# Transformer layer with sparse attention, gated delta rule and squared-ReLU MLP

A Trainium2 kernel in Tile, and a series of changes to it. Each change is traced through the code, then its result is given.

The kernel runs one transformer layer on 256 tokens. Weight units of 2,048 columns (640 in `sm`) arrive in `raw` tiles over the sync queue, are split into high and low float32r parts six blocks ahead, and feed one GEMM block per trip of the main loop. When a sum is complete, its evacuation starts as a Python generator in `tasks`, and `step_tasks` advances each generator to its next `yield`, so delta-rule heads (`gdn`), compression and attention are interleaved with the GEMM blocks in code order. Temporaries come from tagged slots: `page` tiles in `pa1`, `pagea` tiles in `pa2`, PSUM tiles under `side`, `gemm` and `cmp`. Under `tc.manual_schedule()` the code fixes the order, Tile adds the semaphore waits for data and slots, and a `yield` only decides where an instruction is emitted.

## The inputs

The reference program's inputs, by name, type and shape:

~~~text
x: float32 [1, 256, 2048]
rel_table: float32 [32, 8]
ln1_w: float32 [1, 2048]
w_in: float32 [1, 2048, 10792]
cmp_pe_k: float32 [1, 32, 128]
cmp_pe_v: float32 [1, 32, 128]
cmp_w1_k: float32 [1, 4096, 256]
cmp_w2_k: float32 [1, 256, 128]
cmp_w1_v: float32 [1, 4096, 256]
cmp_w2_v: float32 [1, 256, 128]
conv_w: float32 [1, 4, 3072]
a_log: float32 [1, 8]
dt_bias: float32 [1, 8]
gdn_norm_w: float32 [1, 128]
w_pa: float32 [1, 1024, 2048]
w_pb: float32 [1, 1024, 2048]
w_o: float32 [1, 2048, 2048]
ln2_w: float32 [1, 2048]
w_up: float32 [1, 2048, 8192]
w_down: float32 [1, 8192, 2048]
ln_f_w: float32 [2048]
~~~

## The kernel

This version passes the check below.

~~~python
import math
from contextlib import ExitStack
import numpy as np
import concourse.bass as bass
import concourse.tile as tile
from concourse import mybir
import concourse._compat as _compat
def _warn_once_fixed(msg, *args, **kwargs):
    kwargs.pop("level", None)
_compat.warn_once_per_call_stack = _warn_once_fixed
_compat.log.warn_once_per_call_stack = _warn_once_fixed
F32 = mybir.dt.float32
FR = mybir.dt.float32r
BF = mybir.dt.bfloat16
AF = mybir.ActivationFunctionType
OP = mybir.AluOpType
AX = mybir.AxisListType
T = 256
D = 2048
KD = D // 128
H = 8
HD = 128
EPS = 1e-6
NEG = -1e30
NCMP = 15
LOOK = 6
NRAW = 6
VEC_LN, VEC_CONV, VEC_NORM, VEC_ADT, VEC_PE, VEC_W2 = 0, 48, 144, 145, 161, 225
NVEC = 737
SCALE = HD ** -0.5
class Unit:
    def __init__(self, src, gemm, evac=None, cols=2048, prep=None):
        self.src, self.gemm, self.evac, self.cols, self.prep = src, gemm, evac or {}, cols, prep
def build(tc, xt, lnv, vecs, rel, onehot, win, wsm, wc, wpab, wo, wup, wdn, out):
    nc = tc.nc
    ctx = ExitStack()
    V, S, G, PE = nc.vector, nc.scalar, nc.gpsimd, nc.tensor
    cst = ctx.enter_context(tc.tile_pool(name="cst", bufs=1))
    dram = ctx.enter_context(tc.tile_pool(name="dr", bufs=1, space=bass.MemoryType.DRAM))
    stream = ctx.enter_context(tc.tile_pool(name="stream", bufs=1))
    tmp = ctx.enter_context(tc.tile_pool(name="tmp", bufs=1))
    hold = ctx.enter_context(tc.tile_pool(name="hold", bufs=1))
    psum = ctx.enter_context(tc.tile_pool(name="psum", bufs=1, space=bass.MemoryType.PSUM))
    ctx.enter_context(tc.manual_schedule())
    def sideps(name="sp"):
        return psum.tile([128, 512], F32, name=name, tag="side", bufs=4)
    def gps(name="gp"):
        return psum.tile([128, 512], F32, name=name, tag="gemm", bufs=3)
    def act(o, i, f, **kw):
        return S.activation(o, i, f, **kw)
    raws = {}
    units = []
    blocks = []
    def load(u, q, n=2):
        un = units[u]
        w = un.cols // 4
        if q % 2 == 0:
            raws[u, q // 2] = stream.tile([128, 2 * w], F32, name="raw", tag="raw", bufs=NRAW)
        o = (q % 2) * w
        nc.sync.dma_start(out=raws[u, q // 2][:, o:o + n * w], in_=un.src[:, q * w:(q + n) * w])
    whs, wls = {}, {}
    def split(b):
        u, q = blocks[b]
        w = units[u].cols // 4
        raw = raws[u, q // 2][:, (q % 2) * w:(q % 2) * w + w]
        wh = whs[b] = stream.tile([128, w], FR, name="wh", tag="wh", bufs=LOOK + 1)
        wl = wls[b] = stream.tile([128, w], FR, name="wl", tag="wl", bufs=LOOK + 1)
        act(wh, raw, AF.Copy)
        V.tensor_tensor(wl, raw, wh.bitcast(F32), op=OP.subtract)
    lnt = cst.tile([128, 3, KD], F32, name="lnt")
    nc.scalar.dma_start(out=lnt, in_=lnv)
    xT = hold.tile([128, KD, T], F32, name="xT", tag="o32")
    ln1, ln2, lnf = lnt[:, 0], lnt[:, 1], lnt[:, 2]
    xs = hold.tile([128, KD, 2 * T], FR, name="xs", tag="xs")
    vec = cst.tile([128, NVEC], F32, name="vec")
    ident = cst.tile([128, 128], F32, name="ident")
    identb = cst.tile([128, 128], BF, name="identb")
    ones = cst.tile([128, 128], F32, name="ones")
    tri = cst.tile([128, 128], F32, name="tri")
    strict = cst.tile([128, 128], F32, name="strict")
    maskneg = cst.tile([128, 128], BF, name="maskneg")
    lmask = cst.tile([128, 2, 128], F32, name="lmask")
    bmask = cst.tile([128, 4, 32], F32, name="bmask")
    sq = cst.tile([128, 128], F32, name="sq")
    id32 = cst.tile([128, 32], F32, name="id32")
    sel = cst.tile([60, 30], F32, name="sel")
    half = cst.tile([128, 2], F32, name="half")
    mhalf = cst.tile([128, 2], F32, name="mhalf")
    cpad = [cst.tile([128, 260], F32, name=f"cpad{i}") for i in range(3)]
    pcs = [cst.tile([128, 2, 128], F32, name=f"pc{i}") for i in range(2)]
    kall = cst.tile([128, 2, 527], F32, name="kall")
    vall = cst.tile([128, 2, 2, 2, 128], F32, name="vall")
    vcp = cst.tile([128, 2, 128], F32, name="vcp")
    tabl = cst.tile([33, 8], F32, name="tabl")
    zs = cst.tile([128, T], F32, name="zs")
    R = cst.tile([128, T], F32, name="R")
    R2 = R
    sqs = cst.tile([128, T], F32, name="sqs")
    gb = cst.tile([128, 2, 40], F32, name="gb")
    gg = cst.tile([128, 2, 8], F32, name="gg")
    eG = cst.tile([128, 8], F32, name="eG")
    neG = cst.tile([128, 8], F32, name="neG")
    eR = cst.tile([128, 8], F32, name="eR")
    tvec = dram.tile([8, 512], F32, name="tvec")
    tskew = dram.tile([128, 8, 512], F32, name="tskew")
    ldr = [dram.tile([4, 32, 2, 32], F32, name=f"ldr{i}") for i in range(3)]
    G.memset(half, 0.5)
    def consts_pool():
        G.memset(ones, 1.0)
        G.memset(zs, 0.0)
        G.memset(mhalf, -0.5)
        G.affine_select(ident, ones, pattern=[[1, 128]], compare_op=OP.is_equal, fill=0.0, base=0,
                        channel_multiplier=-1)
        G.affine_select(tri, ones, pattern=[[1, 128]], compare_op=OP.is_ge, fill=0.0, base=0,
                        channel_multiplier=-1)
        G.affine_select(strict, ones, pattern=[[-1, 128]], compare_op=OP.is_gt, fill=0.0, base=0,
                        channel_multiplier=1)
        G.affine_select(maskneg, zs[:, :128], pattern=[[1, 128]], compare_op=OP.is_ge, fill=NEG, base=0,
                        channel_multiplier=-1)
        G.tensor_copy(identb, ident)
        G.memset(lmask, 0.0)
        for b in range(2):
            G.memset(lmask[64 * b + 32:64 * b + 64, 0, 64 * b:64 * b + 32], -1.0)
        G.memset(lmask[64:128, 1, 0:64], -1.0)
        G.memset(bmask, 0.0)
        for b in range(4):
            G.memset(bmask[32 * b:32 * b + 32, b, :], 1.0)
        G.tensor_tensor(id32, ident[:, 0:32], ident[:, 32:64], op=OP.add)
        for b in range(2, 4):
            G.tensor_tensor(id32, id32, ident[:, 32 * b:32 * b + 32], op=OP.add)
        for c in cpad:
            G.memset(c[:, 0:4], 0.0)
        for p in pcs:
            G.memset(p, 0.0)
        G.tensor_tensor(sel, ident[:60, 0:30], ident[:60, 30:60], op=OP.add)
    def row_stat(sq, dst, power):
        ps = sideps()
        for c in range(2):
            PE.matmul(ps[:, c * 128:(c + 1) * 128], sq[:, c * 128:(c + 1) * 128], ones, start=True, stop=True)
        col = tmp.tile([128, 2], F32, name="rc", tag="rc", bufs=2)
        V.tensor_scalar(col, ps[:, 0:256:128], 1.0 / D, EPS, op0=OP.mult, op1=OP.add)
        if power == -0.5:
            G.tensor_tensor(col, col, mhalf, op=OP.pow)
            yield
        else:
            V.reciprocal(col, col)
        dg = tmp.tile([128, 2, 128], F32, name="dg", tag="dg", bufs=1)
        for c in range(2):
            V.tensor_scalar(dg[:, c], ident, col[:, c:c + 1], None, op0=OP.mult)
        yield
        ps = sideps()
        PE.matmul(ps[:, :T], ones, dg.rearrange("p c t -> p (c t)"), start=True, stop=True)
        act(dst, ps[:, :T], AF.Copy)
    tasks = []
    def spawn(gen):
        tasks.append(gen)
    def start(gen):
        tasks.append(gen)
        advance(gen)
    def advance(g):
        try:
            next(g)
        except StopIteration:
            tasks.remove(g)
    def wait(n):
        for _ in range(n):
            yield
    def step_tasks():
        cnt["step"] += 1
        for g in list(tasks):
            advance(g)
    def mm3(ps, wh, wl, rhs, M, first, last):
        for j, r in enumerate(rhs):
            PE.matmul(ps[:M, :], wh[:, j * M:(j + 1) * M], r, start=(first and j == 0), stop=False)
            PE.matmul(ps[:M, :T], wl[:, j * M:(j + 1) * M], r[:, :T], start=False, stop=(last and j == 3))
    def dense(rhs, M=128, nq=4, tag=None):
        st = {}
        def gemm(q, wh, wl):
            if q % nq == 0:
                st["ps"] = gps() if tag is None else psum.tile([128, 512], F32, name="gp", tag=tag, bufs=1)
            mm3(st["ps"], wh, wl, [rhs(4 * q + j) for j in range(4)], M, q % nq == 0, q % nq == nq - 1)
            return st["ps"]
        return gemm
    def xsr(k):
        return xs[:, k, :]
    def psum_add(ps, M=128):
        a = tmp.tile([128, T], F32, name="a", tag="a", bufs=2)
        act(a[:M], ps[:M, T:2 * T], AF.Copy)
        t = tmp.tile([128, T], F32, name="t", tag="t", bufs=2)
        V.tensor_tensor(t[:M], ps[:M, :T], a[:M], op=OP.add)
        return t
    pool_a2 = tc.alloc_tile_pool(name="pa2", bufs=1)
    pool_a1 = tc.alloc_tile_pool(name="pa1", bufs=1)
    PG1 = {0: 6, .5: 5, .25: 2, 1: 8, 2: 6, 8: 1}
    PG2 = {0: 4, 1: 6, 1.5: 2, 2: 4, 3: 2, 4: 1}
    def page(shape, dt=F32, name="pg", kb=1):
        return pool_a1.tile(shape, dt, name=name, tag=f"g{int(4 * kb)}", bufs=PG1[kb])
    def pagea(shape, dt=F32, name="pg", kb=1):
        return pool_a2.tile(shape, dt, name=name, tag=f"a{int(2 * kb)}", bufs=PG2[kb])
    osp = {}
    th = {}
    pp = {}
    gk, gv, gz, qt, kc, vraw = {}, {}, {}, {}, {}, {}
    cnt = {"cp": 0, "pc": 0, "at": 0, "step": 0, "last": -9, "fs": 0}
    done = set()
    def ev_gdn(h, which):
        def ev(ps):
            t = psum_add(ps)
            cp = cpad[cnt["cp"] % 3]
            cnt["cp"] += 1
            V.tensor_tensor(cp[:, 3:259], t, R, op=OP.mult)
            yield
            cw = vec[:, VEC_CONV:VEC_CONV + 96].rearrange("p (u j) -> p u j", j=4)[:, which * 8 + h, :]
            y = page([128, T], name="y")
            act(y, cp[:, 0:T], AF.Copy, scale=cw[:, 0:1])
            yield
            for j in range(1, 4):
                V.scalar_tensor_tensor(y, cp[:, j:j + T], cw[:, j:j + 1], y, op0=OP.mult, op1=OP.add)
            yield
            e = page([128, T], name="e")
            act(e, y, AF.Tanh)
            yield
            if which == 2:
                o = gv[h] = page([128, T], name="gv")
            else:
                if h not in gk:
                    gk[h] = page([128, 2, T], name="gkq", kb=2)
                o = gk[h][:, 1 - which, :]
            V.scalar_tensor_tensor(o, e, 1.0, y, op0=OP.add, op1=OP.mult)
            if which == 2:
                spawn(gdn(h))
        return ev
    def ev_z(h):
        def ev(ps):
            t = psum_add(ps)
            z = page([128, T], name="z")
            V.scalar_tensor_tensor(z, t, 0.5, R, op0=OP.mult, op1=OP.mult)
            yield
            e = page([128, T], name="ez")
            act(e, z, AF.Tanh)
            yield
            V.scalar_tensor_tensor(z, e, 1.0, z, op0=OP.add, op1=OP.mult)
            gz[h] = z
        return ev
    def ev_small(ps):
        t = psum_add(ps, 40)
        s = page([128, T], name="sm")
        V.tensor_tensor(s[:40], t[:40], R[:40], op=OP.mult)
        yield from small(s)
    def small(s):
        yield from wait(4)
        ps = sideps()
        for c in range(2):
            PE.transpose(ps[:, c * 40:(c + 1) * 40], s[:40, c * 128:(c + 1) * 128], ident[:40, :40])
        n = page([128, 2, 40], name="smn")
        V.tensor_copy(n.rearrange("p c k -> p (c k)"), ps[:, :80])
        act(gb, n, AF.Tanh, scale=0.5)
        V.tensor_scalar(gb, gb, 0.5, 0.5, op0=OP.mult, op1=OP.add)
        dtb = vec[:, VEC_ADT + 8:VEC_ADT + 16].rearrange("p (o h) -> p o h", o=1).to_broadcast([128, 2, 8])
        nal = page([128, 8], name="nal", kb=0)
        act(nal, vec[:, VEC_ADT:VEC_ADT + 8], AF.Exp)
        V.tensor_scalar(nal, nal, -1.0, None, op0=OP.mult)
        a = page([128, 2, 8], name="sa", kb=0)
        V.tensor_tensor(a, n[:, :, 24:32], dtb, op=OP.add)
        m = page([128, 6, 2, 8], name="sw")
        ab, e, y, dl, ln, ry = (m[:, i] for i in range(6))
        V.tensor_scalar(ab, a, 0.0, None, op0=OP.min)
        V.tensor_scalar(dl, a, 0.0, None, op0=OP.max)
        V.tensor_tensor(ab, ab, dl, op=OP.subtract)
        act(e, ab, AF.Exp)
        V.tensor_scalar(y, e, 1.0, None, op0=OP.add)
        act(ln, y, AF.Ln)
        V.reciprocal(ry, y)
        V.tensor_scalar(y, y, -1.0, None, op0=OP.add)
        V.tensor_tensor(e, e, y, op=OP.subtract)
        V.tensor_tensor(e, e, ry, op=OP.mult)
        V.tensor_tensor(ln, ln, e, op=OP.add)
        V.tensor_tensor(ln, ln, dl, op=OP.add)
        V.tensor_tensor(gg, ln, nal.rearrange("p (o h) -> p o h", o=1).to_broadcast([128, 2, 8]), op=OP.mult)
        yield
        yield
        yield
        yield
        ps = sideps()
        PE.matmul(ps[:, 0:8], tri, gg[:, 1, :], start=True, stop=True)
        PE.matmul(ps[:, 8:16], strict, gg[:, 0, :], start=True, stop=True)
        act(eG, ps[:, 0:8], AF.Exp)
        act(eR, ps[:, 8:16], AF.Exp)
        V.tensor_scalar(neG, eG, -1.0, None, op0=OP.mult)
        done.add("small")
    def gdn(h):
        while "small" not in done:
            yield
        def flat(t):
            return t.rearrange("p c t -> p (c t)")
        kq, vT = gk[h], gv[h]
        e1 = page([128, 2, 128], name="e1")
        for c in range(2):
            V.tensor_scalar(e1[:, c], strict, gg[:, c, h:h + 1], None, op0=OP.mult)
        yield
        pT = sideps("pT")
        for i in range(4):
            PE.transpose(pT[:, i * 128:(i + 1) * 128], kq[:, i // 2, (i % 2) * 128:(i % 2) * 128 + 128], ident)
        ss = page([128, 16], name="ss", kb=0)
        for i in range(4):
            act(sq, pT[:, i * 128:(i + 1) * 128], AF.Square, accum_out=ss[:, i:i + 1])
        kn = page([128, 128], name="kn", kb=.5)
        V.tensor_copy(kn, pT[:, 0:128])
        yield
        V.tensor_scalar(ss[:, 4:8], ss[:, 0:4], EPS, None, op0=OP.add)
        V.reciprocal(ss[:, 10:12], ss[:, 4:6])
        V.tensor_tensor(ss[:, 10:12], ss[:, 10:12], gb[:, :, 32 + h], op=OP.mult)
        V.tensor_tensor(ss[:, 12:13], ss[:, 10:11], eR[:, h:h + 1], op=OP.mult)
        V.tensor_scalar(ss[:, 6:8], ss[:, 6:8], HD * EPS, EPS, op0=OP.mult, op1=OP.add)
        G.tensor_tensor(ss[:, 8:10], ss[:, 4:6], half, op=OP.pow)
        G.tensor_scalar(kn, kn, ss[:, 12:13], None, op0=OP.mult)
        pD = sideps("pD")
        PE.matmul(pD[:, :256], identb, maskneg.rearrange("p (o t) -> p o t", o=1).to_broadcast([128, 2, 128]),
                  start=True, stop=False)
        for c in range(2):
            PE.matmul(pD[:, c * 128:(c + 1) * 128], e1[:, c], tri, start=False, stop=(c == 1))
        dec = page([128, 2, 128], name="dec")
        act(flat(dec), pD[:, :256], AF.Exp)
        yield
        pK = sideps("pK")
        for c in range(2):
            PE.matmul(pK[:, c * 256:(c + 1) * 256], kq[:, 0, c * 128:(c + 1) * 128],
                      kq[:, :, c * 128:(c + 1) * 128], start=True, stop=True)
        lq = page([128, 2, 2, 128], name="lq", kb=2)
        for c in range(2):
            V.scalar_tensor_tensor(lq[:, c], pK[:, c * 256:(c + 1) * 256].rearrange("p (a t) -> p a t", a=2),
                                   ss[:, 10 + c:11 + c],
                                   dec[:, c:c + 1, :].to_broadcast([128, 2, 128]), op0=OP.mult, op1=OP.mult)
        ld = ldr[h % 3]
        yield
        for b in range(4):
            nc.sync.dma_start(out=ld[b], in_=lq[32 * b:32 * b + 32, :, 0, 32 * b:32 * b + 32])
        pV = sideps("pV")
        for c in range(2):
            PE.transpose(pV[:, c * 128:(c + 1) * 128], vT[:, c * 128:(c + 1) * 128], ident)
        vs = page([128, 2, 128], name="vs")
        for c in range(2):
            act(vs[:, c], pV[:, c * 128:(c + 1) * 128], AF.Copy, scale=ss[:, 8 + c:9 + c])
        yield from wait(3)
        while cnt["fs"]:
            yield
        cnt["fs"] = 1
        lb = page([128, 32, 2, 32], name="lb", kb=8)
        nc.sync.dma_start(out=lb.rearrange("p j c w -> p (j c w)"),
                          in_=bass.AP(tensor=ld.tensor, offset=ld.offset, ap=[[2048, 4], [0, 32], [1, 2048]]))
        tb = page([128, 2, 32], name="tb", kb=.25)
        ft = page([128, 2, 32], name="ft", kb=.25)
        G.tensor_copy(tb, id32.rearrange("p (o w) -> p o w", o=1).to_broadcast([128, 2, 32]))
        yield from wait(4)
        for j in range(31):
            w = 31 - j
            G.tensor_tensor(ft[:, :, :w], tb[:, :, j:j + 1].to_broadcast([128, 2, w]), lb[:, j, :, j + 1:],
                            op=OP.mult)
            G.tensor_tensor(tb[:, :, j + 1:], tb[:, :, j + 1:], ft[:, :, :w], op=OP.subtract)
            if j % 2:
                yield
        cnt["fs"] = 0
        xt_ = page([128, 2, 128], name="xt")
        for c in range(2):
            G.tensor_tensor(xt_[:, c].rearrange("p (b w) -> p b w", b=4),
                            tb[:, c:c + 1, :].to_broadcast([128, 4, 32]), bmask, op=OP.mult)
        yield from wait(3)
        xm = page([128, 2, 128], name="xm")
        for lev in range(2):
            pX = sideps("pX")
            for c in range(2):
                PE.transpose(pX[:, c * 128:(c + 1) * 128], xt_[:, c], ident)
            act(flat(xm), pX[:, :256], AF.Copy)
            yield
            pA = sideps("pA")
            for c in range(2):
                PE.matmul(pA[:, c * 128:(c + 1) * 128], lq[:, c, 0, :], xm[:, c], start=True, stop=True)
            am = page([128, 2, 128], name="am")
            V.tensor_tensor(am, pA[:, :256].rearrange("p (c t) -> p c t", c=2),
                            lmask[:, lev:lev + 1, :].to_broadcast([128, 2, 128]), op=OP.mult)
            yield from wait(2)
            pB = sideps("pB")
            for c in range(2):
                PE.matmul(pB[:, c * 128:(c + 1) * 128], am[:, c], xt_[:, c], start=True, stop=True)
            V.tensor_tensor(flat(xt_), flat(xt_), pB[:, 0:256], op=OP.add)
            yield from wait(2)
        pv = sideps("pv0")
        PE.matmul(pv[:, :128], xt_[:, 0], vs[:, 0], start=True, stop=True)
        v0 = page([128, 128], name="v0", kb=.5)
        V.tensor_copy(v0, pv[:, :128])
        yield
        po = sideps("po0")
        PE.matmul(po[:, 0:128], kn, v0, start=True, stop=True)
        PE.matmul(po[:, 128:256], lq[:, 0, 1], v0, start=True, stop=True)
        st = page([128, 128], name="st", kb=.5)
        V.tensor_copy(st, po[:, 0:128])
        oo = page([128, 2, 128], name="oo")
        act(oo[:, 0], po[:, 128:256], AF.Copy)
        yield
        pq = sideps("pq")
        for a in range(2):
            PE.matmul(pq[:, a * 128:(a + 1) * 128], kq[:, a, 128:256], st, start=True, stop=True)
        V.scalar_tensor_tensor(vs[:, 1], pq[:, 0:128], neG[:, h:h + 1], vs[:, 1], op0=OP.mult, op1=OP.add)
        act(oo[:, 1], pq[:, 128:256], AF.Copy, scale=eG[:, h:h + 1])
        yield
        pv = sideps("pv1")
        PE.matmul(pv[:, :128], xt_[:, 1], vs[:, 1], start=True, stop=True)
        v1 = page([128, 128], name="v1", kb=.5)
        act(v1, pv[:, :128], AF.Copy)
        yield
        po = sideps("po1")
        PE.matmul(po[:, :128], lq[:, 1, 1], v1, start=True, stop=True)
        V.tensor_tensor(oo[:, 1], po[:, :128], oo[:, 1], op=OP.add)
        yield
        for c in range(2):
            act(sq, oo[:, c], AF.Square, accum_out=ss[:, c:c + 1])
        yield
        V.scalar_tensor_tensor(ss[:, 0:2], ss[:, 0:2], 1.0 / HD, ss[:, 6:8], op0=OP.mult, op1=OP.add)
        G.tensor_tensor(ss[:, 2:4], ss[:, 0:2], mhalf, op=OP.pow)
        yield
        for c in range(2):
            act(oo[:, c], oo[:, c], AF.Copy, scale=ss[:, 2 + c:3 + c])
        yield
        while h not in gz:
            yield
        pO = sideps("pO")
        for c in range(2):
            PE.transpose(pO[:, c * 128:(c + 1) * 128], oo[:, c], ident)
        ob = page([128, T], name="ob")
        V.scalar_tensor_tensor(ob, pO[:, :T], vec[:, VEC_NORM:VEC_NORM + 1], gz[h], op0=OP.mult, op1=OP.mult)
        yield
        o = osp["t"]
        act(o[:, 8 + h, :T], ob, AF.Copy)
        yield
        V.tensor_tensor(o[:, 8 + h, T:], ob, o[:, 8 + h, :T].bitcast(F32), op=OP.subtract)
        done.add(("gdn", h))
    def ev_k(g, w):
        def ev(ps):
            t = psum_add(ps)
            V.tensor_tensor(bass.AP(tensor=kall.tensor, offset=kall[:, g, w * 128:w * 128 + 1].offset,
                                    ap=[kall.ap[0], [271, 2], [1, 128]]),
                            t.rearrange("p (c k) -> p c k", c=2), R.rearrange("p (c k) -> p c k", c=2), op=OP.mult)
            done.add(("k", g, w))
            yield
        return ev
    def ev_v(g, w):
        def ev(ps):
            t = psum_add(ps)
            x = pagea([128, T], name="vx")
            V.tensor_tensor(x, t, R, op=OP.mult)
            yield
            yield
            p = sideps("pvt")
            for c in range(2):
                PE.transpose(p[:, c * 128:(c + 1) * 128], x[:, c * 128:(c + 1) * 128], ident)
            act(vall[:, g, w].rearrange("p c d -> p (c d)"), p[:, :256], AF.Copy)
            done.add(("v", g, w))
        return ev
    def ev_c(kind, g):
        def ev(ps):
            t = psum_add(ps)
            if kind not in kc:
                kc[kind] = pagea([128, 2, T], name="kc", kb=2)
            V.tensor_tensor(kc[kind][:, g], t, R, op=OP.mult)
            yield
        return ev
    cst_ = {}
    def cmp_prep(kind, u):
        def prep():
            s, r0 = divmod(8 * u, 16)
            f = pagea([128, 8, 2, NCMP], name="cf")
            src = kc[kind].rearrange("p g (n r) -> p g n r", r=16)[:, :, s:s + NCMP, r0:r0 + 8]
            pe = vec[:, VEC_PE + 32 * kind + 8 * u:VEC_PE + 32 * kind + 8 * u + 8]
            for g in range(2):
                V.tensor_tensor(f[:, :, g, :], src[:, g].rearrange("p n r -> p r n"),
                                pe.rearrange("p (r o) -> p r o", o=1).to_broadcast([128, 8, NCMP]), op=OP.add)
            yield
            sf = pagea([128, 8, 60], FR, name="sf", kb=2)
            f2 = f.rearrange("p r g n -> p r (g n)")
            act(sf[:, :, 0:30], f2, AF.Copy)
            yield
            V.tensor_tensor(sf[:, :, 30:60], f2, sf[:, :, 0:30].bitcast(F32), op=OP.subtract)
            cst_[kind, u] = sf
        return prep
    def cmp_gemm(kind, u):
        def gemm(q, wh, wl):
            if u == 0 and q == 0:
                cst_["ps"] = psum.tile([128, 512], F32, name="cps", tag="cmp", bufs=1)
            sf, ps = cst_[kind, u], cst_["ps"]
            for j in range(2):
                p = q * 2 + j
                first, last = (u == 0 and p == 0), (u == 3 and p == 7)
                PE.matmul(ps[:60, :T], sf[:, p, :], wh[:, j * T:(j + 1) * T], start=first, stop=False)
                PE.matmul(ps[:60, :T], sf[:, p, :], wl[:, j * T:(j + 1) * T], start=False, stop=last)
            return ps
        return gemm
    def ev_cmp(kind):
        def ev(ps):
            hc = pagea([60, T], name="hc")
            act(hc, ps[:60, :T], AF.Copy)
            yield
            p = sideps("pcs")
            for i in range(2):
                PE.matmul(p[:, 30 * i:30 * i + 30], hc[:, i * 128:(i + 1) * 128], sel, start=True, stop=True)
            w = pagea([128, 4, 60], name="gl")
            x, u, v, y = (w[:, i] for i in range(4))
            V.tensor_copy(x, p[:, :60])
            V.tensor_tensor(u, x, x, op=OP.mult)
            V.tensor_scalar(u, u, 0.044715, 1.0, op0=OP.mult, op1=OP.add)
            V.tensor_tensor(u, u, x, op=OP.mult)
            yield
            act(v, u, AF.Tanh, scale=math.sqrt(2.0 / math.pi))
            if kind:
                yp = pagea([128, 4, 128], name="yp", kb=2)
                G.memset(yp, 0.0)
            yield
            V.scalar_tensor_tensor(y, v, 1.0, x, op0=OP.add, op1=OP.mult)
            w2 = vec[:, VEC_W2 + 256 * kind:VEC_W2 + 256 * kind + 256].rearrange("p (i d) -> p i d", i=2)
            if kind == 0:
                V.tensor_scalar(y, y, 0.5, None, op0=OP.mult)
                yield
                p = sideps("pkc")
                for i in range(2):
                    PE.matmul(p[:, :30], w2[:, i, :], y[:, 30 * i:30 * i + 30], start=(i == 0), stop=(i == 1))
                V.tensor_copy(kall[:, :, 256:271], p[:, :30].rearrange("p (g n) -> p g n", g=2))
            else:
                V.tensor_scalar(yp[:, :, 0:NCMP], y.rearrange("p (a n) -> p a n", a=4), 0.5, None, op0=OP.mult)
                yield
                p = sideps("pvc")
                for g in range(2):
                    for i in range(2):
                        PE.matmul(p[:, g * 128:(g + 1) * 128], yp[:, 2 * i + g, :], w2[:, i, :],
                                  start=(i == 0), stop=(i == 1))
                act(vcp.rearrange("p g d -> p (g d)"), p[:, :256], AF.Copy)
            done.add(("cmp", kind))
        return ev
    def bias_table():
        while ("gdn", 0) not in done:
            yield
        G.memset(tabl[32:33, :], NEG)
        nc.sync.dma_start(out=tabl[:32, :], in_=rel)
        oh = pagea([33, 512], name="oh", kb=2)
        nc.sync.dma_start(out=oh, in_=onehot)
        yield from wait(4)
        p = sideps("pbt")
        PE.matmul(p[:8, :], tabl, oh, start=True, stop=True)
        tv = pagea([8, 512], name="tv", kb=2)
        V.tensor_copy(tv, p[:8, :])
        yield from wait(2)
        nc.sync.dma_start(out=tvec, in_=tv)
        yield from wait(4)
        for i in range(4):
            big = pagea([128, 2, 512], name="big", kb=4)
            nc.sync.dma_start(out=big, in_=bass.AP(tensor=tvec.tensor, offset=tvec.offset + i * 1024,
                                                   ap=[[0, 128], [512, 2], [1, 512]]))
            yield from wait(6)
            nc.sync.dma_start(out=tskew[:, 2 * i:2 * i + 2, :], in_=big)
            yield from wait(6)
        done.add("bias")
    def ev_q(h):
        def ev(ps):
            t = psum_add(ps)
            q = pagea([128, T], name="q")
            V.scalar_tensor_tensor(q, t, SCALE, R, op0=OP.mult, op1=OP.mult)
            yield
            yield from attn(h, q)
        return ev
    def attn(h, q):
        g = h // 4
        need = [("cmp", 0), ("cmp", 1), "bias", "small"] + [("k", g, w) for w in range(2)] + \
               [("v", g, w) for w in range(2)]
        while cnt["at"] >= 2 or cnt["step"] - cnt["last"] < 5 or any(n not in done for n in need):
            yield
        cnt["at"] += 1
        cnt["last"] = cnt["step"]
        tb = pagea([128, 384], name="tb", kb=1.5)
        nc.sync.dma_start(out=tb, in_=bass.AP(tensor=tskew.tensor, offset=tskew.offset + h * 512 + 127,
                                              ap=[[8 * 512 - 1, 128], [1, 384]]))
        yield
        yield
        pA, pB, pC = sideps("sA"), sideps("sB"), sideps("sC")
        PE.matmul(pA[:, :271], q[:, 0:128], kall[:, g, 0:271], start=True, stop=True)
        PE.matmul(pB[:, :271], q[:, 128:256], kall[:, g, 0:271], start=True, stop=True)
        PE.matmul(pC[:, :256], q[:, 128:256], kall[:, g, 271:527], start=True, stop=True)
        s = pagea([128, 2, 384], name="s", kb=3)
        pc = pcs[cnt["pc"] % 2]
        cnt["pc"] += 1
        for i, (p, b) in enumerate(((pA, 128), (pB, 0), (pC, 128))):
            V.tensor_tensor(s[:, :, i * 128:(i + 1) * 128], p[:, :256].rearrange("p (w k) -> p w k", w=2),
                            tb[:, b:b + 128].rearrange("p (o k) -> p o k", o=1).to_broadcast([128, 2, 128]),
                            op=OP.add)
        V.tensor_tensor(pc[:, 0, :NCMP], pA[:, 256:271], tb[:, 159:384:16], op=OP.add)
        V.tensor_tensor(pc[:, 1, :NCMP], pB[:, 256:271], tb[:, 31:256:16], op=OP.add)
        mx = pagea([128, 18], name="mx", kb=0)
        V.tensor_reduce(mx[:, 0:2], s[:, :, 0:128], axis=AX.X, op=OP.max)
        V.tensor_reduce(mx[:, 2:4], s[:, :, 128:384], axis=AX.X, op=OP.max)
        V.tensor_reduce(mx[:, 4:6], pc[:, :, :NCMP], axis=AX.X, op=OP.max)
        V.tensor_scalar(mx[:, 6:12], mx[:, 0:6], -1.0, 1e29, op0=OP.mult, op1=OP.min)
        views = [s[:, 0, 0:128], s[:, 1, 0:128], s[:, 0, 128:384], s[:, 1, 128:384], pc[:, 0, :NCMP],
                 pc[:, 1, :NCMP]]
        yield
        for i, v in enumerate(views):
            act(v, v, AF.Exp, bias=mx[:, 6 + i:7 + i], accum_out=mx[:, 12 + i:13 + i])
            if i % 2:
                yield
        yield
        V.tensor_scalar(mx[:, 12:18], mx[:, 12:18], 1e-30, None, op0=OP.max)
        V.reciprocal(mx[:, 0:6], mx[:, 12:18])
        V.tensor_tensor(mx[:, 0:4].rearrange("p (c w) -> p c w", c=2),
                        mx[:, 0:4].rearrange("p (c w) -> p c w", c=2), gb[:, :, 3 * h + 1:3 * h + 3], op=OP.mult)
        V.tensor_tensor(mx[:, 4:6], mx[:, 4:6], gb[:, :, 3 * h], op=OP.mult)
        for i, v in enumerate(views):
            V.tensor_scalar(v, v, mx[:, i:i + 1], None, op0=OP.mult)
            if i == 2:
                yield
        yield from wait(3)
        pt = pagea([128, 2, 512], name="pt", kb=4)
        for w in range(2):
            p = sideps("pPT")
            for i in range(3):
                PE.transpose(p[:, i * 128:(i + 1) * 128], s[:, w, i * 128:(i + 1) * 128], ident)
            PE.transpose(p[:, 384:512], pc[:, w, :], ident)
            if w:
                V.tensor_copy(pt[:, w], p)
            else:
                act(pt[:, w], p, AF.Copy)
                yield
        yield from wait(3)
        po = sideps("pAo")
        PE.matmul(po[:, :T], vcp[:, g], pt[:, :, 384:512], start=True, stop=False)
        for w in range(2):
            PE.matmul(po[:, :T], vall[:, g, w, 0], pt[:, w, 0:256], start=False, stop=False)
            PE.matmul(po[:, 128:T], vall[:, g, w, 1], pt[:, w, 256:384], start=False, stop=(w == 1))
        o = osp["t"]
        act(o[:, h, :T], po[:, :T], AF.Copy)
        V.tensor_tensor(o[:, h, T:], po[:, :T], o[:, h, :T].bitcast(F32), op=OP.subtract)
        done.add(("attn", h))
        cnt["at"] -= 1
    NTH = 16
    def ev_merge(br, dm):
        def ev(ps):
            t = psum_add(ps)
            V.tensor_tensor(t, t, R, op=OP.mult)
            yield
            x = th[br, dm] = pp["th"].tile([128, T], F32, name="th", tag="th", bufs=NTH)
            act(x, t, AF.Tanh, scale=0.5)
        return ev
    mt = {}
    def ev_pab(dm, hf):
        def ev(ps):
            t = psum_add(ps)
            x = th[hf, dm]
            V.scalar_tensor_tensor(x, x, 1.0, t, op0=OP.add, op1=OP.mult)
            if not hf:
                yield
            else:
                y = th[0, dm]
                V.tensor_tensor(x, x, y, op=OP.add)
                yield
                act(mt["m"][:, dm, :T], x, AF.Copy, scale=0.5)
                yield
                V.scalar_tensor_tensor(mt["m"][:, dm, T:], x, 0.5, mt["m"][:, dm, :T].bitcast(F32),
                                       op0=OP.mult, op1=OP.subtract)
        return ev
    def ev_wo(dm):
        def ev(ps):
            a = tmp.tile([128, T], F32, name="a", tag="a", bufs=2)
            act(a, ps[:, T:], AF.Copy)
            x2 = mt["x"][:, dm, :]
            V.tensor_tensor(a, a, x2, op=OP.add)
            V.tensor_tensor(x2, ps[:, :T], a, op=OP.add)
            yield
            act(mt["xs2"][:, dm, :T], x2, AF.Copy, scale=ln2[:, dm:dm + 1])
            V.scalar_tensor_tensor(mt["xs2"][:, dm, T:], x2, ln2[:, dm:dm + 1],
                                   mt["xs2"][:, dm, :T].bitcast(F32), op0=OP.mult, op1=OP.subtract)
            if dm == 0:
                G.tensor_tensor(sqs, x2, x2, op=OP.mult)
            else:
                q = tmp.tile([128, T], F32, name="q2", tag="q2", bufs=2)
                G.tensor_tensor(q, x2, x2, op=OP.mult)
                G.tensor_tensor(sqs, sqs, q, op=OP.add)
            if dm == 15:
                spawn(stat2())
        return ev
    def stat2():
        yield
        yield from row_stat(sqs, R2, -1)
    def ev_up(f):
        def ev(ps):
            t = psum_add(ps)
            V.scalar_tensor_tensor(t, t, 0.0, t, op0=OP.max, op1=OP.mult)
            yield
            hh = mt["h"][f // 16]
            act(hh[:, f % 16, :T], t, AF.Copy)
            V.tensor_tensor(hh[:, f % 16, T:], t, hh[:, f % 16, :T].bitcast(F32), op=OP.subtract)
        return ev
    def dn_units(f, dm):
        st = {}
        def gemm(j):
            def g(q, wh, wl):
                if j == 0 and q == 0:
                    st["ps"] = gps()
                mm3(st["ps"], wh, wl, [mt["h"][j][:, 4 * q + i, :] for i in range(4)], 128, j == 0 and q == 0,
                    j == 1 and q == 3)
                return st["ps"]
            return g
        u = 32 * f + 2 * dm
        return [Unit(wdn[u], gemm(0)), Unit(wdn[u + 1], gemm(1), {3: ev_dn(f, dm)})]
    def ev_dn(f, dm):
        def ev(ps):
            t = psum_add(ps)
            V.tensor_tensor(t, t, R2, op=OP.mult)
            x2 = mt["x"][:, dm, :]
            V.tensor_tensor(x2, x2, t, op=OP.add)
            yield
            if f == 1:
                if dm == 0:
                    G.tensor_tensor(sqs, x2, x2, op=OP.mult)
                else:
                    q = tmp.tile([128, T], F32, name="q2", tag="q2", bufs=2)
                    G.tensor_tensor(q, x2, x2, op=OP.mult)
                    G.tensor_tensor(sqs, sqs, q, op=OP.add)
        return ev
    WQ, WKV, WG, WZ, WM = 0, 8, 20, 44, 52
    def U(i, ev):
        return Unit(win[i], dense(xsr), {3: ev})
    def gu(h, which):
        return U(WG + which * 8 + h, ev_gdn(h, which))
    zu = [U(WZ + h, ev_z(h)) for h in range(H)]
    sm = Unit(wsm, dense(xsr, 40), {3: ev_small}, cols=640)
    kcu = [U(WKV + g, ev_c(0, g)) for g in range(2)]
    vcu = [U(WKV + 2 + g, ev_c(1, g)) for g in range(2)]
    ksu = {(g, w): U(WKV + 4 + 4 * w + g, ev_k(g, w)) for g in range(2) for w in range(2)}
    vsu = {(g, w): U(WKV + 6 + 4 * w + g, ev_v(g, w)) for g in range(2) for w in range(2)}
    qu = [U(WQ + h, ev_q(h)) for h in range(H)]
    cu = {(k, u): Unit(wc[4 * k + u], cmp_gemm(k, u), {3: ev_cmp(k)} if u == 3 else None, prep=cmp_prep(k, u))
          for k in range(2) for u in range(4)}
    mu = [[U(WM + 16 * br + dm, ev_merge(br, dm)) for br in range(2)] for dm in range(KD)]
    pu = [Unit(wpab[dm], dense(lambda k: osp["t"][:, k, :], nq=2), {1: ev_pab(dm, 0), 3: ev_pab(dm, 1)})
          for dm in range(KD)]
    g3 = [[gu(h, 1), gu(h, 0), gu(h, 2)] for h in range(H)]
    seq = []
    seq += g3[0] + [sm, kcu[0]]
    seq += g3[1] + [kcu[1], vcu[0]]
    seq += g3[2] + [vcu[1], zu[0]]
    seq += g3[3] + [ksu[0, 0], zu[1]]
    seq += g3[4] + [vsu[0, 0], zu[2]]
    seq += g3[5] + [ksu[0, 1], zu[3]]
    seq += g3[6] + [vsu[0, 1], zu[4]]
    seq += g3[7] + [ksu[1, 0], zu[5], cu[0, 0], ksu[1, 1], cu[0, 1], vsu[1, 0], cu[0, 2], vsu[1, 1], cu[0, 3], zu[6]]
    seq += [cu[1, 0], zu[7], cu[1, 1], qu[0], cu[1, 2], qu[1], cu[1, 3]] + qu[2:]
    nM = len(seq)
    NPRE = 8
    for dm in range(NPRE):
        seq += mu[dm]
    nA = len(seq)
    for dm in range(KD):
        seq.append(pu[dm])
        if dm + NPRE < KD:
            seq += mu[dm + NPRE]
    nB = len(seq)
    for dm in range(KD):
        seq.append(Unit(wo[dm], dense(lambda k: mt["m"][:, k, :]), {3: ev_wo(dm)}))
    for f in range(2):
        for t in range(32):
            seq.append(Unit(wup[32 * f + t], dense(lambda k: mt["xs2"][:, k, :]), {3: ev_up(t)}))
        for dm in range(KD):
            seq += dn_units(f, dm)
    units.extend(seq)
    NI = 3
    blocks += [(u, q) for q in range(4) for u in range(NI)]
    u = NI
    while u < len(units):
        n = 2 if units[u].prep else 1
        blocks += [(u + j, q) for q in range(4) for j in range(n)]
        u += n
    units[2].gemm = dense(xsr, tag="cmp")
    sq4 = {}
    def x_split(c):
        for k in range(4 * c, 4 * c + 4):
            act(xs[:, k, :T], xT[:, k, :], AF.Copy, scale=ln1[:, k:k + 1])
            V.scalar_tensor_tensor(xs[:, k, T:], xT[:, k, :], ln1[:, k:k + 1], xs[:, k, :T].bitcast(F32),
                                   op0=OP.mult, op1=OP.subtract)
    def x_square(c):
        x4 = xT[:, 4 * c:4 * c + 4, :]
        if c < 2:
            s2 = page([128, 2, T], name="s2", kb=2)
            s4 = pagea([128, 4, T], name="s4", kb=4)
            G.tensor_tensor(s4, x4, x4, op=OP.mult)
            G.tensor_tensor(s2, s4[:, 0:2], s4[:, 2:4], op=OP.add)
            if c == 0:
                G.tensor_tensor(sqs, s2[:, 0], s2[:, 1], op=OP.add)
            else:
                G.tensor_tensor(sqs, sqs, s2[:, 0], op=OP.add)
                G.tensor_tensor(sqs, sqs, s2[:, 1], op=OP.add)
        else:
            s4 = pagea([128, 4, T], name="s4", kb=4)
            act(s4, x4, AF.Square)
            q = page([128, T], name="q1")
            V.tensor_reduce(q, s4.rearrange("p k t -> p t k"), axis=AX.X, op=OP.add)
            V.tensor_tensor(sqs, sqs, q, op=OP.add)
    for c in range(4):
        for u in range(NI):
            load(u, c, 1)
            if u == 0:
                for k in range(4 * c, 4 * c + 4, 2 if c == 0 else 4):
                    e = k + (2 if c == 0 else 4)
                    nc.sync.dma_start(out=xT[:, k:e, :], in_=xt[:, k:e, :])
    nc.sync.dma_start(out=vec, in_=vecs)
    consts_pool()
    def split_at(b):
        if b >= len(blocks):
            return
        split(b)
        if b < 4 * NI and b % NI == 0:
            x_split(b // NI)
        if b < 4 * NI and b % NI == NI - 1:
            x_square(b // NI)
    act(eG[:, 0:2], half, AF.Tanh)
    for b in range(LOOK):
        split_at(b)
    def stat1():
        V.tensor_scalar(vec[:, VEC_CONV:VEC_CONV + 96], vec[:, VEC_CONV:VEC_CONV + 96], 0.5, None, op0=OP.mult)
        yield from row_stat(sqs, R, -0.5)
        osp["t"] = hold.tile([128, KD, 2 * T], FR, name="osp", tag="o32")
        spawn(bias_table())
        done.add("R")
    pend = []
    pool_b = None
    clock = 0.0
    loaded = 0
    halves = [(u, q) for u, q in blocks if q % 2 == 0]
    at = {x: b for b, x in enumerate(blocks)}
    lastq = [at[u, q + 1] for u, q in halves]
    halves = [x for x in halves if x[0] >= NI]
    for b, (u, q) in enumerate(blocks):
        if b == 4 * nM + 1:
            while not all(("gdn", h) in done for h in range(H)):
                print("gdn late")
                step_tasks()
            pool_a1.release()
            pp["th"] = tc.alloc_tile_pool(name="thp", bufs=1, side="right")
        if b == 4 * nA:
            while tasks:
                print("attn late")
                step_tasks()
            pool_a2.release()
            pool_b = tc.alloc_tile_pool(name="pb", bufs=1)
            mt["m"] = pool_b.tile([128, KD, 2 * T], FR, name="m", tag="m32")
        if b == 4 * nB:
            mt["xs2"] = hold.tile([128, KD, 2 * T], FR, name="xs2", tag="xs")
        if b == 4 * (nB + 16):
            mt["h"] = [hold.tile([128, KD, 2 * T], FR, name="hA", tag="o32"),
                       pool_b.tile([128, KD, 2 * T], FR, name="hB", tag="m32")]
        while loaded < len(halves) and lastq[max(0, loaded + 2 * NI - NRAW)] < b + LOOK:
            load(*halves[loaded])
            loaded += 1
        if "R" in done:
            for f, ps in pend:
                start(f(ps))
            pend = []
        if b == 4 * nB:
            pp["th"].release()
            pool_x = tc.alloc_tile_pool(name="px", bufs=1, side="right")
            mt["x"] = pool_x.tile([128, KD, T], F32, name="x2")
            for c in range(4):
                nc.gpsimd.dma_start(out=mt["x"][:, 4 * c:4 * c + 4, :], in_=xt[:, 4 * c:4 * c + 4, :])
        split_at(b + LOOK)
        if b + 10 < len(blocks):
            un = units[blocks[b + 10][0]]
            if un.prep and blocks[b + 10][1] == 0:
                spawn(un.prep())
        un = units[u]
        ps = un.gemm(q, whs.pop(b), wls.pop(b))
        if b == 4 * NI - 2:
            spawn(stat1())
        if q in un.evac:
            pend.append((un.evac[q], ps))
        clock += 0.44 if un.prep else 1.3
        if clock >= 1.2:
            clock = 0.0
            step_tasks()
    for f, ps in pend:
        start(f(ps))
    while tasks:
        step_tasks()
    for _ in row_stat(sqs, R, -0.5):
        pass
    x2 = mt["x"]
    for dm in range(KD):
        V.scalar_tensor_tensor(x2[:, dm, :], x2[:, dm, :], lnf[:, dm:dm + 1], R, op0=OP.mult, op1=OP.mult)
        if dm % 4 == 3:
            nc.sync.dma_start(out=out[:, dm - 3:dm + 1, :], in_=x2[:, dm - 3:dm + 1, :])
    pool_x.release()
    pool_b.release()
    ctx.close()
def _bucket_onehot():
    d = 255 - np.arange(512)
    n = np.maximum(d, 0)
    nf = np.maximum(n, 1).astype(np.float32)
    large = 16 + (np.log(nf / np.float32(16)) / np.float32(math.log(8)) * np.float32(16)).astype(np.int32)
    large = np.minimum(large, 31)
    b = np.where(n < 16, n, large)
    oh = np.zeros((33, 512), np.float32)
    oh[b[d >= 0], np.nonzero(d >= 0)[0]] = 1.0
    oh[32, d < 0] = 1.0
    return oh
def _units(w):
    k, n = w.shape
    return np.ascontiguousarray(w.reshape(k // 128, 128, n // 128, 128).transpose(2, 1, 0, 3)).reshape(
        n // 128, 128, k)
def _layout(inp):
    f = {k: np.asarray(v) for k, v in inp.items()}
    w_in = f["w_in"][0]
    a = {}
    a["xt"] = np.ascontiguousarray(f["x"][0].T.reshape(KD, 128, T).transpose(1, 0, 2))
    ln = np.stack([f["ln1_w"][0], f["ln2_w"][0], f["ln_f_w"]])
    a["lnv"] = np.ascontiguousarray(ln.reshape(3, KD, 128).transpose(2, 0, 1))
    v = np.zeros((128, NVEC), np.float32)
    v[:, VEC_CONV:VEC_CONV + 96] = f["conv_w"][0].reshape(4, 24, 128).transpose(2, 1, 0).reshape(128, 96)
    v[:, VEC_NORM] = f["gdn_norm_w"][0]
    v[:, VEC_ADT:VEC_ADT + 8] = f["a_log"][0][None]
    v[:, VEC_ADT + 8:VEC_ADT + 16] = f["dt_bias"][0][None]
    for i, s in enumerate("kv"):
        v[:, VEC_PE + 32 * i:VEC_PE + 32 * i + 32] = f["cmp_pe_" + s][0].T
        v[:, VEC_W2 + 256 * i:VEC_W2 + 256 * i + 256] = \
            f["cmp_w2_" + s][0].reshape(2, 128, 128).transpose(1, 0, 2).reshape(128, 256)
    a["vecs"] = v
    a["rel"] = np.ascontiguousarray(f["rel_table"])
    a["onehot"] = _bucket_onehot()
    big = np.concatenate([w_in[:, 0:2560], w_in[:, 2584:6680], w_in[:, 6696:10792]], axis=1)
    a["win"] = _units(big)
    s = np.concatenate([w_in[:, 2560:2584], w_in[:, 6680:6696]], axis=1)
    a["wsm"] = np.ascontiguousarray(s.reshape(KD, 128, 40).transpose(1, 0, 2)).reshape(128, 640)
    a["wc"] = np.concatenate([
        np.ascontiguousarray(f["cmp_w1_" + s][0].reshape(4, 8, 128, 256).transpose(0, 2, 1, 3)).reshape(4, 128, 2048)
        for s in "kv"])
    a["wpab"] = _units(np.concatenate([f["w_pa"][0], f["w_pb"][0]], axis=0))
    a["wo"] = _units(f["w_o"][0])
    a["wup"] = _units(f["w_up"][0])
    wd = _units(f["w_down"][0])
    a["wdn"] = np.ascontiguousarray(wd.reshape(KD, 128, 2, 2, 2048).transpose(2, 0, 3, 1, 4)).reshape(64, 128, 2048)
    return a
_NAMES = ["xt", "lnv", "vecs", "rel", "onehot", "win", "wsm", "wc", "wpab", "wo", "wup", "wdn"]
def kernel(**inputs):
    import concourse.bacc as _bacc
    from concourse.bass_utils import run_bass_kernel_spmd as _run
    arrays = _layout(inputs)
    nc = _bacc.Bacc("TRN2", target_bir_lowering=False, num_devices=1)
    args = [nc.dram_tensor(f"in_{n}_dram", arrays[n].shape, mybir.dt.from_np(arrays[n].dtype),
                           kind="ExternalInput").ap() for n in _NAMES]
    args.append(nc.dram_tensor("out_dram", (128, KD, T), F32, kind="ExternalOutput").ap())
    with tile.TileContext(nc) as tc:
        build(tc, *args)
    r = _run(nc, [{f"in_{n}_dram": arrays[n] for n in _NAMES}], core_ids=[0])
    got = np.asarray(r.results[0]["out_dram"])
    return np.ascontiguousarray(got.transpose(1, 0, 2).reshape(D, T).T)[None]
~~~

## The check

Each version is built for the chip and then run in the instruction-level simulator with its race detector on. The run must end, and the outputs must be finite and agree with the reference within bounds. A version can fail by a data race (a PSUM bank conflict among them), a semaphore race, a deadlock, NaN or inf, wrong values, a read of memory that it has not written, or a refusal by the build. The simulator fills memory that was never written with NaN and refuses most reads of bytes that still belong to an earlier tile. Tile gives a tile its slot at its first write; tiles of one tag take their slots in the order in which the code first writes them, while other ready work may be reordered; a deadlock over slots is found when the kernel is built.

## Change 1, to the kernel above

~~~diff
--- before.py
+++ after.py
@@ -382,8 +382,12 @@
             pB = sideps("pB")
             for c in range(2):
                 PE.matmul(pB[:, c * 128:(c + 1) * 128], am[:, c], xt_[:, c], start=True, stop=True)
+            if lev < 2:
+                for c in range(2):
+                    PE.matmul(pB[:, 256 + c * 128:384 + c * 128], xt_[:, c], am[:, c], start=True, stop=True)
+                V.tensor_tensor(flat(xm), flat(xm), pB[:, 256:512], op=OP.add)
             V.tensor_tensor(flat(xt_), flat(xt_), pB[:, 0:256], op=OP.add)
-            yield from wait(2)
+        yield
         pv = sideps("pv0")
         PE.matmul(pv[:, :128], xt_[:, 0], vs[:, 0], start=True, stop=True)
         v0 = page([128, 128], name="v0", kb=.5)
@@ -535,8 +539,6 @@
             done.add(("cmp", kind))
         return ev
     def bias_table():
-        while ("gdn", 0) not in done:
-            yield
         G.memset(tabl[32:33, :], NEG)
         nc.sync.dma_start(out=tabl[:32, :], in_=rel)
         oh = pagea([33, 512], name="oh", kb=2)
~~~

The change adds matmuls into the upper half of `pB` that update `xm`, moves the pause after both levels, and starts `bias_table` without waiting for the first `gdn`. Two things are to be checked: whether the added matmuls and `xm` update leave the `xt_` result as required, and whether `oh`, `tv` and `big` get `pagea` slots at their earlier place in the order.

`pB` is `[128, 512]` in F32, one 2 KiB bank. The first matmul pair fills columns 0 to 255, the added pair 256 to 511. Each has `start=True`, which by the Trainium skill's PSUM page clears the bank's written-bits and not its data; nothing accumulates, so the first pair's values stand. The added pair reads `xt_` before the add into `xt_`, and Tile keeps that order. The new `xm` reaches nothing: at level 1 `act(flat(xm), pX[:, :256], AF.Copy)` overwrites all 256 columns from the transposed `xt_`, and after level 1 no line reads it. The `xt_` result is unchanged. The last update of `xm` comes six steps after its first write, as its last read did before, because the pause between the levels is gone.

`oh` and `tv` use tag `a4` with four slots. Now they come first, in steps 13 and 17, followed by the two `kc` tiles: four tiles for four slots, and the table matmul and the `tvec` store free the first two. `big` uses the one `a8` slot. The four `s4` tiles were written and read in `x_square` by block 5, each `big` is freed by its own store, and `pt` comes only after "bias".

Verdict: it passes the check.

Result: the version passed the check.

## Change 2, to the kernel above

~~~diff
--- before.py
+++ after.py
@@ -191,7 +191,7 @@
         return t
     pool_a2 = tc.alloc_tile_pool(name="pa2", bufs=1)
     pool_a1 = tc.alloc_tile_pool(name="pa1", bufs=1)
-    PG1 = {0: 6, .5: 5, .25: 2, 1: 8, 2: 6, 8: 1}
+    PG1 = {0: 6, .5: 5, .25: 2, 1: 8, 2: 6, 4: 1, 5: 1}
     PG2 = {0: 4, 1: 6, 1.5: 2, 2: 4, 3: 2, 4: 1}
     def page(shape, dt=F32, name="pg", kb=1):
         return pool_a1.tile(shape, dt, name=name, tag=f"g{int(4 * kb)}", bufs=PG1[kb])
@@ -201,7 +201,7 @@
     th = {}
     pp = {}
     gk, gv, gz, qt, kc, vraw = {}, {}, {}, {}, {}, {}
-    cnt = {"cp": 0, "pc": 0, "at": 0, "step": 0, "last": -9, "fs": 0}
+    cnt = {"cp": 0, "pc": 0, "at": 0, "step": 0, "last": -9, "fs": [0, 0]}
     done = set()
     def ev_gdn(h, which):
         def ev(ps):
@@ -248,7 +248,7 @@
         V.tensor_tensor(s[:40], t[:40], R[:40], op=OP.mult)
         yield from small(s)
     def small(s):
-        yield from wait(4)
+        yield from wait(6)
         ps = sideps()
         for c in range(2):
             PE.transpose(ps[:, c * 40:(c + 1) * 40], s[:40, c * 128:(c + 1) * 128], ident[:40, :40])
@@ -277,10 +277,7 @@
         V.tensor_tensor(ln, ln, e, op=OP.add)
         V.tensor_tensor(ln, ln, dl, op=OP.add)
         V.tensor_tensor(gg, ln, nal.rearrange("p (o h) -> p o h", o=1).to_broadcast([128, 2, 8]), op=OP.mult)
-        yield
-        yield
-        yield
-        yield
+        yield from wait(6)
         ps = sideps()
         PE.matmul(ps[:, 0:8], tri, gg[:, 1, :], start=True, stop=True)
         PE.matmul(ps[:, 8:16], strict, gg[:, 0, :], start=True, stop=True)
@@ -306,7 +303,7 @@
             act(sq, pT[:, i * 128:(i + 1) * 128], AF.Square, accum_out=ss[:, i:i + 1])
         kn = page([128, 128], name="kn", kb=.5)
         V.tensor_copy(kn, pT[:, 0:128])
-        yield
+        yield from wait(2)
         V.tensor_scalar(ss[:, 4:8], ss[:, 0:4], EPS, None, op0=OP.add)
         V.reciprocal(ss[:, 10:12], ss[:, 4:6])
         V.tensor_tensor(ss[:, 10:12], ss[:, 10:12], gb[:, :, 32 + h], op=OP.mult)
@@ -342,24 +339,31 @@
         for c in range(2):
             act(vs[:, c], pV[:, c * 128:(c + 1) * 128], AF.Copy, scale=ss[:, 8 + c:9 + c])
         yield from wait(3)
-        while cnt["fs"]:
-            yield
-        cnt["fs"] = 1
-        lb = page([128, 32, 2, 32], name="lb", kb=8)
-        nc.sync.dma_start(out=lb.rearrange("p j c w -> p (j c w)"),
-                          in_=bass.AP(tensor=ld.tensor, offset=ld.offset, ap=[[2048, 4], [0, 32], [1, 2048]]))
+        lbs = []
+        for i in range(2):
+            while cnt["fs"][i]:
+                yield
+            cnt["fs"][i] = 1
+            lb = page([128, 16, 2, 32], name="lb", kb=4 + i)
+            nc.sync.dma_start(out=lb.rearrange("p j c w -> p (j c w)"),
+                              in_=bass.AP(tensor=ld.tensor, offset=ld.offset + i * 1024,
+                                          ap=[[2048, 4], [0, 32], [1, 1024]]))
+            lbs.append(lb)
+            if i == 0:
+                yield from wait(4)
         tb = page([128, 2, 32], name="tb", kb=.25)
         ft = page([128, 2, 32], name="ft", kb=.25)
         G.tensor_copy(tb, id32.rearrange("p (o w) -> p o w", o=1).to_broadcast([128, 2, 32]))
-        yield from wait(4)
         for j in range(31):
             w = 31 - j
-            G.tensor_tensor(ft[:, :, :w], tb[:, :, j:j + 1].to_broadcast([128, 2, w]), lb[:, j, :, j + 1:],
-                            op=OP.mult)
+            G.tensor_tensor(ft[:, :, :w], tb[:, :, j:j + 1].to_broadcast([128, 2, w]),
+                            lbs[j // 16][:, j % 16, :, j + 1:], op=OP.mult)
             G.tensor_tensor(tb[:, :, j + 1:], tb[:, :, j + 1:], ft[:, :, :w], op=OP.subtract)
-            if j % 2:
+            if j == 15:
+                cnt["fs"][0] = 0
+            if (j % 2 if j < 16 else j % 3 == 0):
                 yield
-        cnt["fs"] = 0
+        cnt["fs"][1] = 0
         xt_ = page([128, 2, 128], name="xt")
         for c in range(2):
             G.tensor_tensor(xt_[:, c].rearrange("p (b w) -> p b w", b=4),
@@ -371,7 +375,7 @@
             for c in range(2):
                 PE.transpose(pX[:, c * 128:(c + 1) * 128], xt_[:, c], ident)
             act(flat(xm), pX[:, :256], AF.Copy)
-            yield
+            yield from wait(2)
             pA = sideps("pA")
             for c in range(2):
                 PE.matmul(pA[:, c * 128:(c + 1) * 128], lq[:, c, 0, :], xm[:, c], start=True, stop=True)
@@ -420,7 +424,7 @@
         yield
         for c in range(2):
             act(oo[:, c], oo[:, c], AF.Copy, scale=ss[:, 2 + c:3 + c])
-        yield
+        yield from wait(2)
         while h not in gz:
             yield
         pO = sideps("pO")
~~~

The change splits `lb` into two half-size tiles with separate `fs` entries, releases the first after step 15, and alters several pauses in `small` and `gdn`. Two things are to be checked: whether each half holds the `ld` rows its steps read until the last of those reads, and whether the `PG1` slots suffice for all heads in flight under the new pacing.

Each half holds 16 of the 32 rows at 64 floats a row. Load `i` starts at `ld.offset + i * 1024`, and step `j` reads `lbs[j // 16][:, j % 16]`. `cnt["fs"][0] = 0` follows step 15, the first half's last read, and `cnt["fs"][1] = 0` follows step 30. The halves hold.

`gkq` and `lq` share tag `g8` with six slots; `gkq` lives to the `pq` matmuls, `lq` to the `po1` matmul. Each block here is one step. `small` now ends in step 27, and 41 yields from `e1` put head 0's `V.tensor_copy(st, po[:, 0:128])` in step 68, its `pq` in 69. By step 60 heads 0, 1 and 2 hold three `gkq` and three `lq`. `gu(3, 1)` ends with block 63, so head 3's first `gkq` write, `V.scalar_tensor_tensor(o, e, 1.0, y, ...)`, comes in step 67 and waits.

The first slot to return is head 0's `gkq`, freed by `pq`, which reads `st`. The `st` copy stands behind the waiting write on VectorE's FIFO queue, as do the weight splits that free `raw`. Nothing can move.

Verdict: it deadlocks.

Result: the version deadlocked.

~~~text
DeadlockException: Deadlock detected!
Tile gkq_1683 (needed by I-1684, InstTensorScalarPtr from kernel.py::229) is waiting for a slot of tag 'g8' of pool 'pa1' (bufs=6); all of that tag's slots are held by gkq_1189, gkq_538, gkq_740, lq_1041, lq_1518, lq_835.
Tile raw_1752 (needed by I-1753, InstDMACopy from kernel.py::60) is waiting for a slot of tag 'raw' (without tag= or offset=, a tile's tag is its name) of pool 'stream' (bufs=6); all of that tag's slots are held by raw_1437, raw_1488, raw_1556, raw_1599, raw_1651, raw_1685.
If the tiles on a line above must be live at the same time, raise bufs= for their tag or give some of them another tag.
  line 957, in kernel: with tile.TileContext(nc) as tc:
~~~

## Change 3, to the kernel above

~~~diff
--- before.py
+++ after.py
@@ -191,7 +191,7 @@
         return t
     pool_a2 = tc.alloc_tile_pool(name="pa2", bufs=1)
     pool_a1 = tc.alloc_tile_pool(name="pa1", bufs=1)
-    PG1 = {0: 6, .5: 5, .25: 2, 1: 8, 2: 6, 8: 1}
+    PG1 = {0: 6, .5: 5, .25: 2, 1: 8, 2: 6, 4: 1, 5: 1}
     PG2 = {0: 4, 1: 6, 1.5: 2, 2: 4, 3: 2, 4: 1}
     def page(shape, dt=F32, name="pg", kb=1):
         return pool_a1.tile(shape, dt, name=name, tag=f"g{int(4 * kb)}", bufs=PG1[kb])
@@ -201,7 +201,7 @@
     th = {}
     pp = {}
     gk, gv, gz, qt, kc, vraw = {}, {}, {}, {}, {}, {}
-    cnt = {"cp": 0, "pc": 0, "at": 0, "step": 0, "last": -9, "fs": 0}
+    cnt = {"cp": 0, "pc": 0, "at": 0, "step": 0, "last": -9, "fs": [0, 0]}
     done = set()
     def ev_gdn(h, which):
         def ev(ps):
@@ -248,7 +248,7 @@
         V.tensor_tensor(s[:40], t[:40], R[:40], op=OP.mult)
         yield from small(s)
     def small(s):
-        yield from wait(4)
+        yield from wait(6)
         ps = sideps()
         for c in range(2):
             PE.transpose(ps[:, c * 40:(c + 1) * 40], s[:40, c * 128:(c + 1) * 128], ident[:40, :40])
@@ -277,10 +277,7 @@
         V.tensor_tensor(ln, ln, e, op=OP.add)
         V.tensor_tensor(ln, ln, dl, op=OP.add)
         V.tensor_tensor(gg, ln, nal.rearrange("p (o h) -> p o h", o=1).to_broadcast([128, 2, 8]), op=OP.mult)
-        yield
-        yield
-        yield
-        yield
+        yield from wait(6)
         ps = sideps()
         PE.matmul(ps[:, 0:8], tri, gg[:, 1, :], start=True, stop=True)
         PE.matmul(ps[:, 8:16], strict, gg[:, 0, :], start=True, stop=True)
@@ -306,7 +303,7 @@
             act(sq, pT[:, i * 128:(i + 1) * 128], AF.Square, accum_out=ss[:, i:i + 1])
         kn = page([128, 128], name="kn", kb=.5)
         V.tensor_copy(kn, pT[:, 0:128])
-        yield
+        yield from wait(2)
         V.tensor_scalar(ss[:, 4:8], ss[:, 0:4], EPS, None, op0=OP.add)
         V.reciprocal(ss[:, 10:12], ss[:, 4:6])
         V.tensor_tensor(ss[:, 10:12], ss[:, 10:12], gb[:, :, 32 + h], op=OP.mult)
@@ -342,24 +339,31 @@
         for c in range(2):
             act(vs[:, c], pV[:, c * 128:(c + 1) * 128], AF.Copy, scale=ss[:, 8 + c:9 + c])
         yield from wait(3)
-        while cnt["fs"]:
-            yield
-        cnt["fs"] = 1
-        lb = page([128, 32, 2, 32], name="lb", kb=8)
-        nc.sync.dma_start(out=lb.rearrange("p j c w -> p (j c w)"),
-                          in_=bass.AP(tensor=ld.tensor, offset=ld.offset, ap=[[2048, 4], [0, 32], [1, 2048]]))
+        lbs = []
+        for i in range(2):
+            while cnt["fs"][i]:
+                yield
+            cnt["fs"][i] = 1
+            lb = page([128, 16, 2, 32], name="lb", kb=4 + i)
+            nc.sync.dma_start(out=lb.rearrange("p j c w -> p (j c w)"),
+                              in_=bass.AP(tensor=ld.tensor, offset=ld.offset + i * 1024,
+                                          ap=[[2048, 4], [0, 32], [1, 1024]]))
+            lbs.append(lb)
+            if i == 0:
+                yield from wait(4)
         tb = page([128, 2, 32], name="tb", kb=.25)
         ft = page([128, 2, 32], name="ft", kb=.25)
         G.tensor_copy(tb, id32.rearrange("p (o w) -> p o w", o=1).to_broadcast([128, 2, 32]))
-        yield from wait(4)
         for j in range(31):
             w = 31 - j
-            G.tensor_tensor(ft[:, :, :w], tb[:, :, j:j + 1].to_broadcast([128, 2, w]), lb[:, j, :, j + 1:],
-                            op=OP.mult)
+            G.tensor_tensor(ft[:, :, :w], tb[:, :, j:j + 1].to_broadcast([128, 2, w]),
+                            lbs[j // 16][:, j % 16, :, j + 1:], op=OP.mult)
             G.tensor_tensor(tb[:, :, j + 1:], tb[:, :, j + 1:], ft[:, :, :w], op=OP.subtract)
-            if j % 2:
+            if j == 15:
+                cnt["fs"][0] = 0
+            if (j % 2 if j < 16 else j % 3 == 0):
                 yield
-        cnt["fs"] = 0
+        cnt["fs"][1] = 0
         xt_ = page([128, 2, 128], name="xt")
         for c in range(2):
             G.tensor_tensor(xt_[:, c].rearrange("p (b w) -> p b w", b=4),
@@ -371,7 +375,7 @@
             for c in range(2):
                 PE.transpose(pX[:, c * 128:(c + 1) * 128], xt_[:, c], ident)
             act(flat(xm), pX[:, :256], AF.Copy)
-            yield
+            yield from wait(2)
             pA = sideps("pA")
             for c in range(2):
                 PE.matmul(pA[:, c * 128:(c + 1) * 128], lq[:, c, 0, :], xm[:, c], start=True, stop=True)
@@ -420,7 +424,7 @@
         yield
         for c in range(2):
             act(oo[:, c], oo[:, c], AF.Copy, scale=ss[:, 2 + c:3 + c])
-        yield
+        yield from wait(2)
         while h not in gz:
             yield
         pO = sideps("pO")
@@ -740,15 +744,15 @@
           for dm in range(KD)]
     g3 = [[gu(h, 1), gu(h, 0), gu(h, 2)] for h in range(H)]
     seq = []
-    seq += g3[0] + [sm, kcu[0]]
-    seq += g3[1] + [kcu[1], vcu[0]]
-    seq += g3[2] + [vcu[1], zu[0]]
-    seq += g3[3] + [ksu[0, 0], zu[1]]
-    seq += g3[4] + [vsu[0, 0], zu[2]]
-    seq += g3[5] + [ksu[0, 1], zu[3]]
-    seq += g3[6] + [vsu[0, 1], zu[4]]
-    seq += g3[7] + [ksu[1, 0], zu[5], cu[0, 0], ksu[1, 1], cu[0, 1], vsu[1, 0], cu[0, 2], vsu[1, 1], cu[0, 3], zu[6]]
-    seq += [cu[1, 0], zu[7], cu[1, 1], qu[0], cu[1, 2], qu[1], cu[1, 3]] + qu[2:]
+    seq += g3[0] + [sm, kcu[0], kcu[1], vcu[0]]
+    seq += g3[1] + [vcu[1], zu[0]]
+    seq += g3[2] + [ksu[0, 0], zu[1]]
+    seq += g3[3] + [vsu[0, 0], zu[2]]
+    seq += g3[4] + [ksu[0, 1], zu[3]]
+    seq += g3[5] + [vsu[0, 1], zu[4]]
+    seq += g3[6] + [ksu[1, 0], zu[5]]
+    seq += g3[7] + [zu[6], cu[0, 0], ksu[1, 1], cu[0, 1], vsu[1, 0], cu[0, 2], vsu[1, 1], cu[0, 3]]
+    seq += [zu[7], cu[1, 0], qu[0], cu[1, 1], qu[1], cu[1, 2], qu[2], cu[1, 3]] + qu[3:]
     nM = len(seq)
     NPRE = 8
     for dm in range(NPRE):
~~~

The change splits `lb` into two tiles with separate `fs` entries, adjusts pauses, and reorders the projection and compression units in `seq`. Two things are to be checked: whether the `a2` slots serve `cf`, `hc` and `gl` while `q` tiles wait in `attn` for `("cmp", 1)`, and whether the `PG1` slots and `lb` halves serve all overlapping `gdn` heads in the new order.

`PG2[1]` gives tag `a2` six slots. Until `("cmp", 1)` is done only four `q` tiles exist; with `hc` and `gl` that makes six, and the last `cf` is read before its GEMM. That place holds, and each `lb` half is free before the next head asks.

Tag `g4` has eight slots. From head 1 on, head h writes `vs` in step 20h+29, `xt` in 20h+49 and `oo` in 20h+65. At step 165 head 5 still holds `vs`, `xt` and its `z`, head 6 `vs`, head 7 `gv` and `e1`. `zu[6]`, now right after `g3[7]`, adds a `z` and its `ez`: eight. `act(oo[:, 0], ...)` waits on ScalarE.

`ez` is freed by the last VectorE line of `ev_z`, but `gdn(7)` precedes it in `tasks` and emits `V.tensor_copy(kn, pT[:, 0:128])` first. ScalarE and VectorE may not read one PSUM bank together (the Trainium skill's PSUM page), so Tile holds that copy behind the four `Square` reads of `pT`, which queue behind `oo`. Head 5's `pv1` needs a VectorE update behind the same copy, and the `pD` matmuls that free `e1` come after `pv1` on the tensor engine. The circle closes.

Verdict: it deadlocks.

Result: the version deadlocked.

~~~text
DeadlockException: Deadlock detected!
Tile raw_4174 (needed by I-4175, InstDMACopy from kernel.py::60) is waiting for a slot of tag 'raw' (without tag= or offset=, a tile's tag is its name) of pool 'stream' (bufs=6); all of that tag's slots are held by raw_3879, raw_3934, raw_4004, raw_4025, raw_4087, raw_4118.
Tile oo_4145 (needed by I-4146, InstActivation from kernel.py::50) is waiting for a slot of tag 'g4' of pool 'pa1' (bufs=8); all of that tag's slots are held by e1_4113, ez_4116, gv_4068, vs_3254, vs_3754, xt_3744, z_3698, z_4076.
If the tiles on a line above must be live at the same time, raise bufs= for their tag or give some of them another tag.
  line 957, in kernel: with tile.TileContext(nc) as tc:
~~~

## Change 4, to the kernel above

~~~diff
--- before.py
+++ after.py
@@ -541,14 +541,13 @@
         nc.sync.dma_start(out=tabl[:32, :], in_=rel)
         oh = pagea([33, 512], name="oh", kb=2)
         nc.sync.dma_start(out=oh, in_=onehot)
-        yield from wait(4)
+        yield
+        yield
         p = sideps("pbt")
         PE.matmul(p[:8, :], tabl, oh, start=True, stop=True)
         tv = pagea([8, 512], name="tv", kb=2)
         V.tensor_copy(tv, p[:8, :])
-        yield from wait(2)
         nc.sync.dma_start(out=tvec, in_=tv)
-        yield from wait(4)
         for i in range(4):
             big = pagea([128, 2, 512], name="big", kb=4)
             nc.sync.dma_start(out=big, in_=bass.AP(tensor=tvec.tensor, offset=tvec.offset + i * 1024,
~~~

The change shortens the pause before the table matmul in `bias_table` and removes those around the store of `tv` to `tvec`. Two things are to be checked: whether the first broadcast load into `big` waits until the store to `tvec` has landed, and whether the matmul waits for `tabl` and `oh` with no circular wait between the sync queue and the tensor engine.

`nc.sync.dma_start(out=tvec, in_=tv)` is now followed at once by the first `big` load, which reads 1,024 floats, rows 0 and 1 of `tvec`, for all 128 partitions. Two transfers on one queue are not ordered by the queue when the later one reads what the earlier one writes. The load's access pattern names `tvec.tensor`, so it is a read after the store's write, and Tile makes the sync engine wait for the store's full completion count before it issues the load. The removed pauses only spaced the code.

The matmul reads `tabl` and `oh`. Their writers are `G.memset` on row 32, the `rel` load on rows 0 to 31 and the `onehot` load, all earlier in code, and the matmul waits for all three. The sync queue then stops at the store until `V.tensor_copy(tv, p[:8, :])` has run. GEMMs ahead of the matmul use splits of `raw` tiles loaded earlier, and `load` is called only when `lastq[...] < b + LOOK`, after the last split of the half six back. Every wait points backwards in code. Two `kc` tiles, `oh` and `tv` fit the four `a4` slots.

Verdict: it passes the check.

Result: the version passed the check.
